# A change to a kernel

A Trainium2 kernel in raw Bass. Each change is traced through the code before it is run; then its result is given, and at the end why.

## The inputs

From the reference program:

~~~python
D_MODEL = 1024
BATCH = 1
SEQ = 1024
DEPTH = 2
N_A = DEPTH // 2
N_B = DEPTH - N_A
E_A = D_MODEL
CONV_WIDTH = 3
CONV_GROUPS = 16
N_HEADS = 8
QK_NOPE = 64
QK_ROPE = 32
V_HEAD = 64
KV_RANK = 256
Q_RANK = 384
E_B = N_HEADS * V_HEAD
ROPE_THETA = 10000.0
Q_BLOCK = 128
SOFTMAX_SCALE = 1.0 / math.sqrt(QK_NOPE + QK_ROPE)
EPS = 1e-6
kernel_name = "yoco_shortconv_mla_hybrid"
_drawn_inputs = setup_inputs
def setup_inputs(seed: int = 0) -> dict:
    key = jax.random.key(seed)
    ks = jax.random.split(key, 16)
    f32 = jnp.float32
    def w(k, shape, fan_in):
        return jax.random.normal(k, shape, f32) * (fan_in ** -0.5)
    def gain(k, shape):
        return 1.0 + 0.1 * jax.random.normal(k, shape, f32)
    x = jax.random.normal(ks[0], (BATCH, SEQ, D_MODEL), f32)
    positions = jnp.broadcast_to(jnp.arange(SEQ, dtype=jnp.int32), (BATCH, SEQ))
    return {
        "x": x,
        "positions": positions,
        "a_norm": gain(ks[1], (N_A, D_MODEL)),
        "a_w_in": w(ks[2], (N_A, D_MODEL, 4 * E_A), D_MODEL),
        "a_conv": w(ks[3], (N_A, CONV_WIDTH, E_A), CONV_WIDTH),
        "a_w_out": w(ks[4], (N_A, E_A, D_MODEL), E_A),
        "kv_norm": gain(ks[5], (D_MODEL,)),
        "w_dkv": w(ks[6], (D_MODEL, KV_RANK + QK_ROPE), D_MODEL),
        "ckv_norm": gain(ks[7], (KV_RANK,)),
        "w_ukv": w(ks[8], (KV_RANK, N_HEADS * (QK_NOPE + V_HEAD)), KV_RANK),
        "b_norm": gain(ks[9], (N_B, D_MODEL)),
        "b_w_in": w(ks[10], (N_B, D_MODEL, Q_RANK + E_B), D_MODEL),
        "b_q_norm": gain(ks[11], (N_B, Q_RANK)),
        "b_w_uq": w(ks[12], (N_B, Q_RANK, N_HEADS * (QK_NOPE + QK_ROPE)), Q_RANK),
        "b_w_out": w(ks[13], (N_B, E_B, D_MODEL), E_B),
        "final_norm": gain(ks[14], (D_MODEL,)),
    }
def setup_inputs(seed=0):
    import zlib
    import numpy as np
    out = dict(_drawn_inputs(seed))
    spreads = {}
    factors = {'kv_norm': 6.12, 'ckv_norm': 6.095, 'b_norm': 6.09, 'b_q_norm': 8.0}
    for name, (base, spread) in spreads.items():
        noise = np.random.default_rng([zlib.crc32(name.encode()), seed]).standard_normal(out[name].shape)
        drawn = base * np.exp(spread * noise) if base else spread * noise
        out[name] = __import__('jax').numpy.asarray(drawn.astype(out[name].dtype))
    for name, factor in factors.items():
        out[name] = (out[name] * factor).astype(out[name].dtype)
    return out
~~~

## The kernel

This version passes the check below. Parts that the changes do not touch are left out, as marked.

~~~python
from contextlib import ExitStack
import numpy as np
import concourse.bass as bass
from concourse import mybir
F32 = mybir.dt.float32
F32R = mybir.dt.float32r
BF16 = mybir.dt.bfloat16
I32 = mybir.dt.int32
ALU = mybir.AluOpType
ACT = mybir.ActivationFunctionType
AX_X = mybir.AxisListType.X
P = 128
S = 1024
D = 1024
KC = D // P
TB = S // P
HALF = 512
CONV_WIDTH = 3
HEADS = 8
PAIRS = HEADS // 2
NOPE, ROPE, VH = 64, 32, 64
RH = ROPE // 2
KV_RANK, Q_RANK = 256, 384
CKV, CQ = KV_RANK // P, Q_RANK // P
GC = HEADS * VH // P
SCALE = 1.0 / float(np.sqrt(np.float64(NOPE + ROPE)))
EPS = 1e-6
# ... lines 28 to 58 left out
def trunk(nc, x, positions, a_norm, a_w_in, a_conv, a_w_out, kv_norm, w_dkv, ckv_norm, w_ukv,
          b_norm, b_w_in, b_q_norm, b_w_uq, b_w_out, final_norm, const, out):
    x_d = x.rearrange("a (t p) d -> p (a t) d", p=P)
    out_d = out.rearrange("a (t p) d -> p (a t) d", p=P)
# ... lines 63 to 68 left out
    w_bo_d = b_w_out.rearrange("a (k p) n -> p (a k) n", p=P)
    x2_d = nc.dram_tensor("x2_scratch", [S, D], F32, kind="Internal").ap()
    x2_d = x2_d.rearrange("(t p) d -> p t d", p=P)
    with ExitStack() as ctx:
        def sem(name):
            return ctx.enter_context(nc.semaphore(name))
# ... lines 75 to 87 left out
        ssq = const_sb("ssq", [P, 2 * TB])
        msq = const_sb("msq", [P, 2 * TB])
        rms = const_sb("rms", [P, 2 * TB])
# ... lines 91 to 96 left out
        def at(name, kib, shape, dt=F32):
            return nc.alloc_sbuf_tensor_at(name, shape, dt, offset=arena + kib * K)
# ... lines 99 to 148 left out
        rs_wide = at("rs_wide", 88, [P, TB, 2, VH])
        gs = at("gs", 92, [P, S])
        og = at("og", 112, [P, GC, S])
        u_raw = at("u_raw", 64, [P, 10, P])
# ... lines 153 to 166 stand in the diff
        ones = cst[:, C_ONE:C_ONE + 1]
        ps = ctx.enter_context(nc.psum_tensor("ps", [P, 4, 2 * HALF], F32))
        s_ident = sem("identity_in")
        s_ga = sem("a_norm_in")
# ... lines 171 to 221 left out
        s_pjv = sem("proj_evac_dve")
        s_sphi = sem("split_hi")
        s_splo = sem("split_lo")
        s_s = sem("scores_done")
# ... lines 226 to 228 left out
        s_t = sem("p_transposed")
# ... lines 230 to 236 left out
        s_og = sem("og_done")
        s_ogh = sem("og_hi")
        s_ogl = sem("og_lo")
        s_wb = [sem("wb_in0"), sem("wb_in1")]
# ... lines 241 to 247 stand in the diff
        s_fm = sem("final_ms_half")
        s_fms = sem("final_ms")
        s_fr = sem("final_rsqrt")
        s_y = sem("y_normed")
        s_out = [sem("out_written0"), sem("out_written1")]
# ... lines 253 to 255 left out
        b_tiles += [("b", c * P, g_b) for c in range(CQ + GC)]
# ... lines 257 to 265 left out
        def tile_done(n):
            return n + 3
        def slot_free(n):
            return n + 1
# ... lines 270 to 275 stand in the diff
            def load_w_in(j, t, part):
                sp.dma_start(raw[:, t % 2], w_in_d[:, :, bass.ds(j * P + (part * D - P), P)]
                             ).then_inc(s_raw[t % 2], 16)
            def rows(n, source):
                return g_rows[G_OFF[n]:G_OFF[n] + source.shape[0], :], source
            sp.dma_start(cst[:, C_ID:C_ID + P], const[:, C_ID:C_ID + P]).then_inc(s_ident, 16)
            sp.dma_start(*rows(0, a_norm.rearrange("a (k p) -> (a k) p", p=P))).then_inc(s_ga, 16)
            load_w_in(1, 0, 1)
            for t in range(4):
                sp.dma_start(x_in[:, t, :], x_d[:, t, :]).then_inc(s_x[t], 16)
            load_w_in(1, 1, 2)
            for t in range(4, TB):
                sp.dma_start(x_in[:, t, :], x_d[:, t, :]).then_inc(s_x[t], 16)
            others = [rows(1, kv_norm.rearrange("(k p) -> k p", p=P)),
# ... lines 290 to 295 left out
            for dst, src in others:
                sp.dma_start(dst, src).then_inc(s_const, 16)
            for t, part in ((2, 3), (3, 0)):
                sp.wait_ge(s_wlo, slot_free(t))
                load_w_in(1, t, part)
            with sp.Fori(2, KC + 1) as j:
                for t, part in enumerate((1, 2, 3, 0)):
                    sp.wait_ge(s_wlo, slot_free(4 * j + (t - 4)))
                    load_w_in(j, t, part)
            with sp.Fori(1, KC // 2 + 1) as i:
                for t in range(2):
                    sp.wait_ge(s_wlo, slot_free(2 * i + (OUT0 + t - 2)))
                    sp.dma_start(raw[:, t], w_out_d[:, :, bass.ds(i * 2 * P + (t - 2) * P, P)]
                                 ).then_inc(s_raw[t], 16)
            def load_b(e):
                kind, col, _ = b_tiles[e]
                n = B0 + e
                sp.wait_ge(s_wlo, slot_free(n))
                dst = raw[:, n % 2]
                if kind == "rope":
                    cols = [(0, col, ROPE), (ROPE, col + RH, RH), (ROPE + RH, col, RH)]
# ... lines 317 to 319 left out
                else:
                    src = w_dkv_d if kind == "dkv" else w_b_d
                    sp.dma_start(dst, src[:, :, col:col + P]).then_inc(s_raw[n % 2], 16)
            def write_x2(t):
                sp.wait_ge(s_x2s, t + 1)
                sp.dma_start(x2_d[:, t, :], x2_st[t % 2][:]).then_inc(s_x2w[t % 2], 16)
            load_b(0)
            load_b(1)
            sp.wait_ge(s_tile, tile_done(B0 - 1))
            sp.dma_start(pos_i[:], positions[0:1, :].broadcast_to([P, S])).then_inc(s_pos, 16)
# ... lines 330 to 334 left out
            def load_pair(c):
                per = NOPE + ROPE
                for odd, base_col in ((0, 0), (1, P // 2)):
# ... lines 338 to 340 left out
                    for to, frm, m in parts:
                        sp.dma_start(u_raw[:, odd * CQ:(odd + 1) * CQ, to:to + m],
                                     w_uq_d[:, :, bass.ds(c * 2 * per + odd * per + frm, m)]
                                     ).then_inc(s_u, 16)
                for what in range(2):
                    for odd in range(2):
                        sp.dma_start(u_raw[:, 2 * CQ + what * CKV:2 * CQ + (what + 1) * CKV,
                                           odd * NOPE:(odd + 1) * NOPE],
                                     w_ukv_d[:, :, bass.ds(c * 4 * NOPE + (2 * odd + what) * NOPE, NOPE)]
                                     ).then_inc(s_u, 16)
            load_pair(0)
            sp.wait_ge(s_clo, CKV + CQ)
            sp.dma_start(g_f[:], final_norm.rearrange("(a d) -> a d", a=1).broadcast_to([P, D])
                         ).then_inc(s_gf, 16)
# ... lines 355 to 418 stand in the diff
                for half in halves:
                    if half == 1 and mid is not None:
                        mid()
                    cols = slice(half * HALF, (half + 1) * HALF)
                    for k in range(nk):
                        if before is not None and half == halves[0]:
                            before(k)
                        for i, (w, z) in enumerate(((wh, xh), (wh, xl), (wl, xh))):
                            mm = nc.tensor.matmul(dst[:, cols], w(k), z(k, cols),
                                                  start=(k == 0 and i == 0),
                                                  stop=(k == nk - 1 and i == 2))
                return mm
# ... lines 431 to 434 left out
            def widened(dst, wide):
                for t in range(TB):
                    mm = nc.tensor.transpose(dst[:, t * P:(t + 1) * P], wide[:, t, :], ident)
                return mm
            def square_sums(dst, of, first):
                for t in range(TB):
                    mm = nc.tensor.matmul(dst[:, first + t:first + t + 1], of[:, t * P:(t + 1) * P],
# ... lines 442 to 449 left out
            def x_units(first, last):
                for u in range(first, last):
# ... lines 452 to 455 left out
                    for t in range(4):
                        if k == 0:
                            pe.wait_ge(s_x[4 * half + t], 16)
                        mm = nc.tensor.transpose(bank[:, t * P:(t + 1) * P],
                                                 x_in[:, 4 * half + t, k * P:(k + 1) * P], ident)
                    mm.then_inc(s_xtp, 1)
# ... lines 462 to 510 left out
            def stream_back(t):
                if t >= 1:
                    pe.wait_ge(s_x2s, t)
                for k in range(KC):
                    mm = nc.tensor.transpose(ps[:, 3, k * P:(k + 1) * P],
# ... lines 516 to 520 left out
            def rotated_key():
                pe.wait_ge(s_kr, 1)
                pe.wait_ge(s_cn, CKV + CQ)
                for half in range(2):
                    mm = nc.tensor.matmul(ps[:, 3, half * HALF:(half + 1) * HALF],
# ... lines 526 to 548 left out
            def project(name, c, bank):
                dst = ps[:, bank // 2, bank % 2 * HALF:(bank % 2 + 1) * HALF]
                half = int(name[-1])
                cols = slice(half * HALF, (half + 1) * HALF)
                if name[0] == "r":
                    for t in range(4):
                        mm = nc.tensor.transpose(dst[:, t * P:(t + 1) * P],
                                                 rs_wide[:, 4 * half + t].rearrange("p a b -> p (a b)"),
                                                 ident)
                elif name[:2] == "vt":
                    for t in range(4):
                        kb = 4 * half + t
                        mm = nc.tensor.transpose(dst[:, t * P:(t + 1) * P],
                                                 v_t[:, kb * P:(kb + 1) * P], ident)
                else:
                    first, nk = {"qe": (0, CQ), "qo": (CQ, CQ), "k": (2 * CQ, CKV),
                                 "v": (2 * CQ + CKV, CKV)}[name[:-1]]
                    for k in range(nk):
# ... lines 567 to 569 left out
                        for i, (w, z) in enumerate(passes):
                            mm = nc.tensor.matmul(dst, w[:, first + k, :], z,
                                                  start=(k == 0 and i == 0),
                                                  stop=(k == nk - 1 and i == 2))
                mm.then_inc(s_pj, 1)
            def scores(h, g, q):
                width = (g + 1) * 2 * P
                qs = slice((2 * g + q) * P, (2 * g + q + 1) * P)
                for at0 in range(0, width, HALF):
                    w = min(HALF, width - at0)
                    dst = ps[:, q, at0:at0 + w]
                    last = at0 + w == width
                    for i, (a, b) in enumerate(((q_h, k_h), (q_h, k_l), (q_l, k_h))):
                        mm = nc.tensor.matmul(dst, a[h][:, qs], b[h][:, at0:at0 + w],
                                              start=(i == 0), stop=(i == 2 and not last))
                    if last:
                        mm = nc.tensor.matmul(ps[:, q, width - 2 * P:width], identb[:], maskb[:, q, :],
                                              start=False, stop=True)
                mm.then_inc(s_s, 1)
# ... lines 589 to 591 left out
            for i, name in enumerate(PROJ):
                if i >= 4:
                    was = PROJ[i - 4]
                    if was in BY_ACT:
                        pe.wait_ge(s_pja, act_count(None, was))
                    else:
                        pe.wait_ge(s_pjv, dve_count(None, was))
                if name == "qe0":
                    pe.wait_ge(s_clo, CKV + CQ)
                if name == "vt0":
                    pe.wait_ge(s_pja, act_count(None, "v1"))
                project(name, None, PRO_BANKS[i % 4])
            pe.wait_ge(s_ev, evacuated(LAST))
            pe.wait_ge(s_splo, split_done(0, "qe"))
            pe.wait_ge(s_krlo, 2)
            scores(0, 3, 0)
# ... lines 608 to 613 stand in the diff
                    if i == 0:
                        pe.wait_ge(s_exp, 16 * c + (2 * step + 2))
                    pe.wait_ge(s_tl, 20 * c + (n + 1))
                    for j in range(2):
                        for q in range(2):
                            kb = 2 * i + j
                            mm = nc.tensor.transpose(
                                ps[:, 2, (n % 2) * HALF + (2 * j + q) * P:
                                   (n % 2) * HALF + (2 * j + q + 1) * P],
                                prob[q][:, kb * P:(kb + 1) * P], ident)
                    mm.then_inc(s_t, 1)
                def score(step, q):
                    nxt = next_scores(step, last)
                    if nxt is not None:
                        nh, ng, number = nxt
                        if q == 0 and step == 3:
                            pe.wait_ge(s_splo, split_done(c, "qo"))
                        if q == 0 and step == 7:
                            pe.wait_ge(s_splo, 6 + split_done(c, "qe"))
                        pe.wait_ge(s_exp, 16 * c + (number + q - 1))
                        scores(nh, ng, q)
                def times_v(step):
                    h, g = STEPS[step]
                    pe.wait_ge(s_o, 8 * c + (step + 1))
                    pe.wait_ge(s_splo, split_done(c, "vo" if h else "ve"))
                    for kb in range(2 * g + 2):
                        if kb % 2 == 0:
                            pe.wait_ge(s_tl, 20 * c + (2 + t_before(step) + kb // 2 + 1))
                        for part in (pt_h[step % 2], pt_l[step % 2]):
                            mm = nc.tensor.matmul(ps[:, 3, 0:2 * P], vv[h][:, kb, :], part[:, kb, :],
                                                  start=(kb == 0 and part is pt_h[step % 2]),
# ... lines 645 to 654 stand in the diff
                            pe.wait_ge(s_pja, act_count(c, was))
                        else:
                            pe.wait_ge(s_pjv, dve_count(c, was, last))
                    if name == "k0":
                        pe.wait_ge(s_ulo, c + 2)
                    if name == "vt0":
                        pe.wait_ge(s_pja, act_count(c, "v1"))
                    project(name, c, 7)
                for step, (_, g) in enumerate(STEPS):
                    before, after = units_of(step, last)
# ... lines 665 to 676 left out
                    if step == 7:
                        times_v(step)
                    for name in after[1:]:
                        unit(name)
# ... lines 681 to 706 stand in the diff
                return nc.scalar.activation(dst, src, ACT.Copy, **more)
            def weight_hi(n, slot):
                act.wait_ge(s_tile, slot_free(n))
                copy(w_h[:, slot], raw[:, slot]).then_inc(s_whi, 1)
            act.wait_ge(s_gtp, 1)
            copy(gt[:, 0:KC], ps[:, 2, 0:KC]).then_inc(s_gt, 1)
            def x_hi(u):
                half, k = u // KC, u % KC
                bank = ps[:, 2 + u % 4 // 2, u % 2 * HALF:(u % 2 + 1) * HALF]
                act.wait_ge(s_xtp, u + 1)
                copy(act_h[:, k, half * HALF:(half + 1) * HALF], bank).then_inc(s_xhi, 1)
# ... lines 718 to 725 left out
            for t in range(TB):
                nc.scalar.activation(junk[:, t, :], x_in[:, t, :], ACT.Square,
                                     accum_out=ssq[:, t:t + 1]).then_inc(s_xsq, 1)
# ... lines 729 to 731 left out
            copy(gt[:, KC:], ps[:, 2, KC:G_ROWS]).then_inc(s_gt, 1)
            act.wait_ge(s_rt, 1)
            copy(r_bc[:], ps[:, 3]).then_inc(s_rsb, 1)
# ... lines 735 to 740 left out
            with act.Fori(0, KC) as j:
# ... lines 742 to 748 left out
                copy(y_h[:, j, :], cv[:]).then_inc(s_yhi, 1)
            def stream(i, t, last):
# ... lines 751 to 758 left out
                copy(act_h[:, m, :], xt[:, m, :]).then_inc(s_x2hi, 1)
# ... lines 760 to 811 left out
            copy(k_h[0][NOPE:P, :], ps[NOPE:P, 3]).then_inc(s_krhi, 1)
            copy(k_h[1][0:NOPE, :], ps[0:NOPE, 3]).then_inc(s_krhi, 1)
            def proj_evac(name, c):
# ... lines 815 to 819 left out
                act.wait_ge(s_pj, pj_count(c, name))
                if c is not None and name == "k0":
                    act.wait_ge(s_splo, split_done(c, "ko"))
                if c is not None and name == "vt0":
                    act.wait_ge(s_splo, split_done(c, "vo"))
                if name[:2] == "vt":
                    dst = v_f[:, 4 * half:4 * half + 4, :].rearrange("p a b -> p (a b)")
                else:
                    dst = (k_f if name[0] == "k" else v_t)[:, half * HALF:(half + 1) * HALF]
                copy(dst, src).then_inc(s_pja, 1)
            def split_hi(what):
                odd = 1 if what[1] == "o" else 0
                rows = slice(NOPE, P) if odd else slice(0, NOPE)
# ... lines 833 to 839 left out
            for name in PROJ:
                proj_evac(name, None)
                if name == "k1":
                    act.wait_ge(s_pja, act_count(None, "k1"))
                    split_hi("ke")
                if name == "qe1":
                    act.wait_ge(s_pjv, dve_count(None, "qe1"))
# ... lines 847 to 858 left out
            act.wait_ge(s_pja, act_count(None, "vt1"))
            split_hi("ve")
            def attention(c, last):
                def o_low(step):
                    act.wait_ge(s_pv, 8 * c + (step + 1))
# ... lines 864 to 870 stand in the diff
                        n = t_before(step) + i
                        act.wait_ge(s_t, 20 * c + (n + 1))
                        copy(pt_h[step % 2][:, 2 * i:2 * i + 2, :].rearrange("p a b -> p (a b)"),
                             ps[:, 2, n % 2 * HALF:(n % 2 + 1) * HALF]).then_inc(s_th, 1)
                    nxt = next_scores(step, last)
                    def next_exp(q):
                        number = nxt[2]
                        if q == 0:
                            act.wait_ge(s_t, 20 * c + (t_before(step) + g + 1))
# ... lines 880 to 882 left out
                    for i in range(min(2, g + 1)):
                        hi(i)
                    for name in before:
                        proj_evac(name, c)
                    for i in range(2, g + 1):
# ... lines 888 to 890 left out
                        hi(i)
                    if step == 0:
                        if not last:
                            act.wait_ge(s_u, 192 * c + 384)
                            act.wait_ge(s_pj, 12 * c + 10)
                            copy(u_h[:], u_raw[:]).then_inc(s_uhi, 1)
# ... lines 897 to 902 stand in the diff
                    if step == 3 and not last:
                        act.wait_ge(s_s, 16 * c + 8)
                        act.wait_ge(s_pja, act_count(c, "k1"))
                        split_hi("ke")
                    if step == 4 and not last:
                        act.wait_ge(s_pjv, dve_count(c, "qe1"))
                        split_hi("qe")
# ... lines 910 to 937 stand in the diff
            attention(PAIRS - 1, True)
            for t in range(TB):
                for half in range(2):
                    cols = slice(half * HALF, (half + 1) * HALF)
                    n = 2 * t + half
# ... lines 943 to 949 stand in the diff
            def rsqrt(first, n, waited):
                pool.wait_ge(s_ms, waited)
                nc.gpsimd.tensor_tensor(rms[:, first:first + n], msq[:, first:first + n],
                                        cst[:, C_POW:C_POW + 1].broadcast_to([P, n]),
                                        ALU.pow).then_inc(s_pow, 1)
            def weight_gain(n, fill, slot, gain):
                pool.wait_ge(s_raw[slot], fill)
                nc.gpsimd.tensor_tensor(raw[:, slot], raw[:, slot],
                                        gain.unsqueeze(2).broadcast_to([P, KC, P]), ALU.mult
# ... lines 959 to 980 left out
            def split_lo(what, number):
                odd = 1 if what[1] == "o" else 0
                rows = slice(NOPE, P) if odd else slice(0, NOPE)
                pool.wait_ge(s_sphi, number + 1)
                if not isinstance(number, int) or number > 0:
                    pool.wait_ge(s_splo, number)
                if what[0] == "q":
                    dst, src, hi = q_l[odd][:], q_f[odd][:], q_h[odd][:]
                elif what[0] == "k":
                    dst, src, hi = k_l[odd][rows, :], k_f[rows, :], k_h[odd][rows, :]
                else:
                    dst, src = vv[odd][:, :, VH:2 * VH], v_f[:, :, odd * VH:(odd + 1) * VH]
                    hi = vv[odd][:, :, 0:VH]
                nc.gpsimd.tensor_tensor(dst, src, hi.bitcast(F32), ALU.subtract).then_inc(s_splo, 1)
            for number, what in enumerate(("ke", "qe", "ve")):
                split_lo(what, number)
            def widen(c, done):
                pool.wait_ge(s_rr, c + 1)
                pool.wait_ge(s_splo, done)
# ... lines 1000 to 1025 left out
        def _(dve):
            tt, ts, stt = nc.vector.tensor_tensor, nc.vector.tensor_scalar, nc.vector.scalar_tensor_tensor
# ... lines 1028 to 1043 left out
            def x_lo(u):
                half, k = u // KC, u % KC
                cols = slice(half * HALF, (half + 1) * HALF)
# ... lines 1047 to 1138 left out
            rows = slice(0, 2 * ROPE)
# ... lines 1140 to 1154 left out
            def rotary_tables():
# ... lines 1156 to 1160 left out
                tt(zk[:], zk[:], tq[1][rows, :], ALU.mult).then_inc(s_kr, 1)
# ... lines 1162 to 1196 left out
            tt(u_l[:], u_raw[:], u_h[:].bitcast(F32), ALU.subtract).then_inc(s_ulo, 1)
            evacuate(8)
            for k in range(CQ):
# ... lines 1200 to 1203 left out
                tt(cq_l[k][:], zc[:, CKV + k, :], cq_h[:, k, :].bitcast(F32), ALU.subtract
                   ).then_inc(s_clo, 1)
            evacuate(9)
            dve.wait_ge(s_krhi, 2)
            tt(k_l[0][NOPE:P, :], ps[NOPE:P, 3], k_h[0][NOPE:P, :].bitcast(F32), ALU.subtract
               ).then_inc(s_krlo, 1)
# ... lines 1210 to 1215 stand in the diff
                cols = slice(half * HALF, (half + 1) * HALF)
                bank = PRO_BANKS[PROJ.index(name) % 4] if c is None else 7
                src = ps[:, bank // 2, bank % 2 * HALF:(bank % 2 + 1) * HALF]
                dve.wait_ge(s_pj, pj_count_last(name) if last else pj_count(c, name))
                if name[0] == "r":
                    tt(gs[:, cols], src, gate[:, c, cols], ALU.mult).then_inc(s_pjv, 1)
                    return
                odd = 1 if name[1] == "o" else 0
                if c is not None and half == 0:
                    dve.wait_ge(s_splo, split_done(c, "qo" if odd else "qe"))
                tt(q_f[odd][:, cols], src, tq[odd][:, cols], ALU.mult).then_inc(s_pjv, 1)
            for name in PROJ:
                proj_evac(name, None)
            def row_max(number, c, step, q):
                slot = 2 * (step % 2) + q
                g = STEPS[step % 8][1]
                dve.wait_ge(s_s, 16 * c + (number + 1))
# ... lines 1233 to 1235 left out
                ts(smaxn[:, slot:slot + 1], smax[:, slot:slot + 1], -SCALE, None, ALU.mult
# ... lines 1237 to 1239 left out
            def attention(c, last):
                def o_add(step):
                    h, g = STEPS[step]
                    if step == 0:
                        dve.wait_ge(s_og, c + 1)
                    dve.wait_ge(s_om, 8 * c + (step + 1))
                    tt(o_t[h * VH:(h + 1) * VH, g * 2 * P:(g + 1) * 2 * P], ps[0:VH, 3, 0:2 * P],
# ... lines 1247 to 1254 stand in the diff
                    def lo(i):
                        n = t_before(step) + i
                        dve.wait_ge(s_th, 20 * c + (n + 1))
                        dst = pt_l[step % 2][:, 2 * i:2 * i + 2, :].rearrange("p a b -> p (a b)")
                        hi = pt_h[step % 2][:, 2 * i:2 * i + 2, :].rearrange("p a b -> p (a b)")
                        tt(dst, ps[:, 2, n % 2 * HALF:(n % 2 + 1) * HALF], hi.bitcast(F32),
                           ALU.subtract).then_inc(s_tl, 1)
# ... lines 1262 to 1266 left out
                    if nxt is not None:
                        row_max(nxt[2], c, step + 1, 0)
                        row_max(nxt[2] + 1, c, step + 1, 1)
                    for name in before:
                        proj_evac(name, c, last)
                    for i in range(2, g + 1):
                        lo(i)
# ... lines 1274 to 1287 stand in the diff
                        proj_evac(name, c, last)
                if last:
# ... lines 1290 to 1326 stand in the diff
_INS = ["x", "positions", "a_norm", "a_w_in", "a_conv", "a_w_out", "kv_norm", "w_dkv", "ckv_norm",
        "w_ukv", "b_norm", "b_w_in", "b_q_norm", "b_w_uq", "b_w_out", "final_norm"]
def kernel(**inputs):
    import concourse.bacc as bacc
# ... lines 1331 to 1343 left out
~~~

## The check

Each version is built for the chip and then run in the instruction-level simulator with its race detector on. The run must end, and the outputs must be finite and agree with the reference within bounds. A version can fail by a data race, a semaphore race, a deadlock, NaN or inf, wrong values, a read of memory that it has not written, or a refusal by the build. The simulator fills memory that was never written with NaN and refuses most reads of bytes that still belong to an earlier tile.

## Change 1, to the kernel above

~~~diff
--- before.py
+++ after.py
@@ -153,14 +153,15 @@
         u_h = at("u_h", 69, [P, 10, P], F32R)
         u_l = at("u_l", 74, [P, 10, P], F32R)
         o_lo = at("o_lo", 180, [VH, 2 * P])
-        og_h = at("og_h", 0, [P, GC, S], F32R)
-        og_l = at("og_l", 16, [P, GC, S], F32R)
+        og_h = at("og_h", 188, [P, GC - 1, S], F32R)
+        og_l = at("og_l", 160, [P, GC - 1, S], F32R)
+        og_h3 = at("og_h3", 0, [P, S], F32R)
+        og_l3 = at("og_l3", 4, [P, S], F32R)
         wb_raw = [at("wb_raw0", 205, [P, D]), at("wb_raw1", 209, [P, D])]
         wb_h = at("wb_h", 140, [P, GC, D], F32R)
         wb_l = at("wb_l", 64, [P, GC, D], F32R)
         g_f = at("g_f", 128, [P, D])
-        x2_r = [at("x2_r0", 48, [P, D]), at("x2_r1", 52, [P, D])]
-        x3 = [at("x3_0", 40, [P, D]), at("x3_1", 44, [P, D])]
+        x3 = [at(f"x3_{t}", o, [P, D]) for t, o in enumerate((132, 136, 156, 172, 201, 213, 176, 112))]
         x3_sq = at("x3_sq", 56, [P, D])
         y_out = [at("y_out0", 32, [P, D]), at("y_out1", 36, [P, D])]
         ident = cst[:, C_ID:C_ID + P]
@@ -241,7 +242,9 @@
         s_wbh = sem("wb_hi")
         s_wbl = sem("wb_lo")
         s_gf = sem("gf_in")
-        s_x2r = [sem("x2_read0"), sem("x2_read1")]
+        s_x2r = [sem(f"x2_read{t}") for t in range(TB)]
+        s_f = sem("early_product")
+        s_fx = sem("early_added")
         s_fin = sem("last_product")
         s_x3 = sem("x3_done")
         s_x3q = sem("x3_squared")
@@ -270,6 +273,43 @@
         def evacuated(n):
             return n + 5
         CONSTS = 6
+        STEPS = [(h, g) for h in range(2) for g in (3, 0, 2, 1)]
+        UNITS = {1: (["k0"], ["k1"]), 2: (["v0"], ["qe0"]), 3: ([], ["qe1"]), 4: (["v1"], ["qo0"]),
+                 5: ([], ["vt0"]), 6: (["qo1"], ["vt1"]), 7: ([], ["r0", "r1"])}
+        EARLY = 4
+        LAST_UNITS = {3: ([], ["f0"]), 4: (["f1"], ["f2"]), 5: (["f3"], ["f4"]),
+                      6: (["f5"], ["f6"]), 7: (["f7"], ["r0", "r1"])}
+        LAST_ORDER = (4, 5, 0, 6, 1, 7, 2, 3)
+        PROJ = [u for s in range(1, 7) for part in UNITS[s] for u in part]
+        ORDER = PROJ + ["r0", "r1"]
+        BY_ACT = ("k0", "k1", "v0", "v1", "vt0", "vt1")
+        BY_DVE = ("qe0", "qe1", "qo0", "qo1", "r0", "r1")
+        PRO_BANKS = (2, 3, 4, 5)
+        def units_of(step, last):
+            return (LAST_UNITS if last else UNITS).get(step, ([], []))
+        def pj_count(c, name):
+            if c is None:
+                return PROJ.index(name) + 1
+            return 12 * c + (10 + ORDER.index(name) + 1)
+        def pj_count_last(name):
+            return 10 + 12 * (PAIRS - 1) + ("r0", "r1").index(name) + 1
+        def act_count(c, name):
+            return BY_ACT.index(name) + 1 if c is None else 6 * c + (6 + BY_ACT.index(name) + 1)
+        SPLITS = ("ke", "qe", "ve", "ko", "vo", "qo")
+        def dve_count(c, name, last=False):
+            if c is None:
+                return BY_DVE.index(name) + 1
+            if last:
+                return 4 + 6 * (PAIRS - 1) + ("r0", "r1").index(name) + 1
+            return 6 * c + (4 + BY_DVE.index(name) + 1)
+        def next_scores(step, last):
+            if step < 7:
+                return STEPS[step + 1] + (2 * (step + 1),)
+            return None if last else STEPS[0] + (16,)
+        def t_before(step):
+            return sum(g + 1 for _, g in STEPS[:step])
+        def split_done(c, what):
+            return 6 * c + (SPLITS.index(what) + 1)
         block = ctx.enter_context(nc.Block())
         @block.sync
         def _(sp):
@@ -355,64 +395,39 @@
             with sp.Fori(0, PAIRS - 1) as c:
                 sp.wait_ge(s_ulo, c + 1)
                 load_pair(c + 1)
+            def load_wb(k):
+                sp.dma_start(wb_raw[k % 2][:], w_bo_d[:, k, :]).then_inc(s_wb[k % 2], 16)
+            def load_x2(t):
+                sp.dma_start(x3[t][:], x2_d[:, t, :]).then_inc(s_x2r[t], 16)
             sp.wait_ge(s_pj, 10 + 12 * (PAIRS - 1))
-            for k in range(GC):
-                if k >= 2:
-                    sp.wait_ge(s_wbl, k - 1)
-                sp.dma_start(wb_raw[k % 2][:], w_bo_d[:, k, :]).then_inc(s_wb[k % 2], 16)
+            load_wb(0)
+            load_wb(1)
             for w in s_x2w:
                 sp.wait_ge(w, 16 * TB // 2)
-            sp.wait_ge(s_t, 20 * PAIRS)
-            def write_out(t):
-                sp.wait_ge(s_y, t + 1)
-                sp.dma_start(out_d[:, t, :], y_out[t % 2][:]).then_inc(s_out[t % 2], 16)
-            for t in range(TB):
-                if t >= 2:
-                    sp.wait_ge(s_x3, 2 * (t - 1))
-                sp.dma_start(x2_r[t % 2][:], x2_d[:, t, :]).then_inc(s_x2r[t % 2], 16)
-                if t >= 2:
-                    write_out(t - 2)
-            write_out(TB - 2)
+            for t in (4, 5, 2, 3):
+                load_x2(t)
+            sp.wait_ge(s_pjv, 4 + 6 * (PAIRS - 1))
+            load_x2(0)
+            load_x2(1)
+            for k in range(2, GC):
+                sp.wait_ge(s_wbl, k - 1)
+                load_wb(k)
+            sp.wait_ge(s_splo, split_done(PAIRS - 1, "vo"))
+            load_x2(6)
+            sp.wait_ge(s_ogl, 1)
+            load_x2(7)
+            def write_out(i):
+                sp.wait_ge(s_y, i + 1)
+                sp.dma_start(out_d[:, LAST_ORDER[i], :], y_out[i % 2][:]).then_inc(s_out[i % 2], 16)
+            for i in range(TB - 1):
+                write_out(i)
             for half in range(2):
                 cols = slice(half * HALF, (half + 1) * HALF)
                 sp.wait_ge(s_y, TB + half)
-                sp.dma_start(out_d[:, TB - 1, cols], y_out[(TB - 1) % 2][:, cols]
+                sp.dma_start(out_d[:, LAST_ORDER[-1], cols], y_out[(TB - 1) % 2][:, cols]
                              ).then_inc(s_out[(TB - 1) % 2], 16)
             sp.wait_ge(s_out[0], 16 * TB // 2)
             sp.wait_ge(s_out[1], 16 * (TB // 2 + 1))
-        STEPS = [(h, g) for h in range(2) for g in (3, 0, 2, 1)]
-        UNITS = {1: (["k0"], ["k1"]), 2: (["v0"], ["qe0"]), 3: ([], ["qe1"]), 4: (["v1"], ["qo0"]),
-                 5: ([], ["vt0"]), 6: (["qo1"], ["vt1"]), 7: ([], ["r0", "r1"])}
-        PROJ = [u for s in range(1, 7) for part in UNITS[s] for u in part]
-        ORDER = PROJ + ["r0", "r1"]
-        BY_ACT = ("k0", "k1", "v0", "v1", "vt0", "vt1")
-        BY_DVE = ("qe0", "qe1", "qo0", "qo1", "r0", "r1")
-        PRO_BANKS = (2, 3, 4, 5)
-        def units_of(step, last):
-            return UNITS.get(step, ([], [])) if not last or step == 7 else ([], [])
-        def pj_count(c, name):
-            if c is None:
-                return PROJ.index(name) + 1
-            return 12 * c + (10 + ORDER.index(name) + 1)
-        def pj_count_last(name):
-            return 10 + 12 * (PAIRS - 1) + ("r0", "r1").index(name) + 1
-        def act_count(c, name):
-            return BY_ACT.index(name) + 1 if c is None else 6 * c + (6 + BY_ACT.index(name) + 1)
-        SPLITS = ("ke", "qe", "ve", "ko", "vo", "qo")
-        def dve_count(c, name, last=False):
-            if c is None:
-                return BY_DVE.index(name) + 1
-            if last:
-                return 4 + 6 * (PAIRS - 1) + ("r0", "r1").index(name) + 1
-            return 6 * c + (4 + BY_DVE.index(name) + 1)
-        def next_scores(step, last):
-            if step < 7:
-                return STEPS[step + 1] + (2 * (step + 1),)
-            return None if last else STEPS[0] + (16,)
-        def t_before(step):
-            return sum(g + 1 for _, g in STEPS[:step])
-        def split_done(c, what):
-            return 6 * c + (SPLITS.index(what) + 1)
         @block.tensor
         def _(pe):
             def products(dst, wh, wl, xh, xl, nk, before=None, halves=(0, 1), mid=None):
@@ -608,6 +623,16 @@
             pe.wait_ge(s_pja, 6)
             pe.wait_ge(s_pjv, 4)
             scores(0, 3, 1)
+            def last_products(dst, t, half, chunks, starts, stops):
+                rows = slice(t * P, (t + 1) * P)
+                cols = slice(half * HALF, (half + 1) * HALF)
+                for k in chunks:
+                    oh, ol = (og_h3, og_l3) if k == GC - 1 else (og_h[:, k, :], og_l[:, k, :])
+                    for i, (a, b) in enumerate(((oh, wb_h), (oh, wb_l), (ol, wb_h))):
+                        mm = nc.tensor.matmul(dst, a[:, rows], b[:, k, cols],
+                                              start=(starts and k == chunks[0] and i == 0),
+                                              stop=(stops and k == chunks[-1] and i == 2))
+                return mm
             def attention(c, last):
                 def turn(step, i):
                     n = t_before(step) + i
@@ -645,10 +670,23 @@
                                                   stop=(kb == 2 * g + 1 and part is pt_l[step % 2]))
                     mm.then_inc(s_pv, 1)
                 def unit(name):
+                    if name[0] == "f":
+                        n = int(name[1:])
+                        if n == 0:
+                            pe.wait_ge(s_wbl, GC - 1)
+                            pe.wait_ge(s_ogl, GC - 1)
+                            pe.wait_ge(s_pjv, 6 * c + 4)
+                        else:
+                            pe.wait_ge(s_fx, n)
+                        last_products(ps[:, 3, HALF:], n // 2, n % 2, range(GC - 1), True, True
+                                      ).then_inc(s_f, 1)
+                        return
                     if name == "r0":
                         pe.wait_ge(s_rsw, c + 1)
-                    if name == "k0" or (last and name == "r0"):
+                    if name == "k0":
                         pe.wait_ge(s_pjv, 6 * c + 4)
+                    elif last and name == "r0":
+                        pe.wait_ge(s_fx, 2 * EARLY)
                     else:
                         was = ORDER[ORDER.index(name) - 1]
                         if was in BY_ACT:
@@ -681,26 +719,19 @@
             with pe.Fori(0, PAIRS - 1) as c:
                 attention(c, False)
             attention(PAIRS - 1, True)
-            def last_products(t, half, chunks):
-                rows = slice(t * P, (t + 1) * P)
-                cols = slice(half * HALF, (half + 1) * HALF)
-                for k in chunks:
-                    for i, (a, b) in enumerate(((og_h, wb_h), (og_h, wb_l), (og_l, wb_h))):
-                        mm = nc.tensor.matmul(ps[:, t % 2, cols], a[:, k, rows], b[:, k, cols],
-                                              start=(k == 0 and i == 0),
-                                              stop=(k == GC - 1 and i == 2))
-                return mm
             pe.wait_ge(s_wbl, GC)
-            pe.wait_ge(s_ogl, GC - 1)
-            for t in range(2):
+            for i in range(2):
                 for half in range(2):
-                    last_products(t, half, range(GC - 1))
+                    last_products(ps[:, i, half * HALF:(half + 1) * HALF], LAST_ORDER[i], half,
+                                  range(GC - 1), True, False)
             pe.wait_ge(s_ogl, GC)
-            for t in range(TB):
+            for i, t in enumerate(LAST_ORDER):
+                some = i < 2 or t < EARLY
                 for half in range(2):
-                    if t >= 2:
-                        pe.wait_ge(s_x3, 2 * (t - 2) + half + 1)
-                    last_products(t, half, range(GC) if t >= 2 else (GC - 1,)).then_inc(s_fin, 1)
+                    if i >= 2:
+                        pe.wait_ge(s_x3, 2 * (i - 2) + half + 1)
+                    last_products(ps[:, i % 2, half * HALF:(half + 1) * HALF], t, half,
+                                  (GC - 1,) if some else range(GC), i >= 2, True).then_inc(s_fin, 1)
         @block.scalar
         def _(act):
             def copy(dst, src, **more):
@@ -864,7 +895,10 @@
                     copy(o_lo[:], ps[VH:P, 3, 0:2 * P]).then_inc(s_om, 1)
                 def og_hi(k):
                     act.wait_ge(s_og, k + 2)
-                    copy(og_h[:, k, :], og[:, k, :]).then_inc(s_ogh, 1)
+                    copy(og_h3[:] if k == GC - 1 else og_h[:, k, :], og[:, k, :]).then_inc(s_ogh, 1)
+                def wb_hi(k):
+                    act.wait_ge(s_wb[k % 2], 16 * (k // 2 + 1))
+                    copy(wb_h[:, k, :], wb_raw[k % 2][:]).then_inc(s_wbh, 1)
                 for step, (h, g) in enumerate(STEPS):
                     before, after = units_of(step, last)
                     def hi(i):
@@ -897,6 +931,9 @@
                         act.wait_ge(s_pja, 6 * c + 6)
                         split_hi("ko")
                         split_hi("vo")
+                        if last:
+                            og_hi(0)
+                            og_hi(1)
                     if step == 1:
                         act.wait_ge(s_pjv, 6 * c + 4)
                         split_hi("qo")
@@ -910,28 +947,28 @@
                     if step == 7 and not last:
                         act.wait_ge(s_pja, act_count(c, "vt1"))
                         split_hi("ve")
-                    if last and 1 <= step <= GC:
-                        k = step - 1
-                        act.wait_ge(s_wb[k % 2], 16 * (k // 2 + 1))
-                        copy(wb_h[:, k, :], wb_raw[k % 2][:]).then_inc(s_wbh, 1)
+                    if last and step == 1:
+                        wb_hi(0)
+                        wb_hi(1)
+                    if last and step == 3:
+                        wb_hi(2)
+                    if last and step == 5:
+                        wb_hi(3)
                     if nxt is not None and g != 3:
                         next_exp(0)
                         if step == 7:
                             o_low(6)
                         next_exp(1)
-                    if last and step == 7:
-                        act.wait_ge(s_s, 16 * PAIRS)
-                        og_hi(0)
+                    if last and step == 2:
+                        og_hi(2)
                     if 1 <= step < 7 or (last and step == 7):
                         o_low(step - 1)
                     for name in after:
                         proj_evac(name, c)
-                    if last and step == 7:
-                        og_hi(1)
                     if step == 7:
                         o_low(step)
                     if last and step == 7:
-                        og_hi(2)
+                        act.wait_ge(s_s, 16 * PAIRS)
                         og_hi(3)
             with act.Fori(0, PAIRS - 1) as c:
                 attention(c, False)
@@ -943,7 +980,7 @@
                     act.wait_ge(s_x3, n + 1)
                     if n >= 2:
                         act.wait_ge(s_x3q, n - 1)
-                    nc.scalar.activation(x3_sq[:, cols], x3[t % 2][:, cols], ACT.Square,
+                    nc.scalar.activation(x3_sq[:, cols], x3[LAST_ORDER[t]][:, cols], ACT.Square,
                                          accum_out=ssq[:, n:n + 1]).then_inc(s_x3q, 1)
         @block.gpsimd
         def _(pool):
@@ -1210,6 +1247,13 @@
             tt(k_l[1][0:NOPE, :], ps[0:NOPE, 3], k_h[1][0:NOPE, :].bitcast(F32), ALU.subtract
                ).then_inc(s_krlo, 1)
             def proj_evac(name, c, last=False):
+                if name[0] == "f":
+                    n = int(name[1:])
+                    part = x3[n // 2][:, n % 2 * HALF:(n % 2 + 1) * HALF]
+                    dve.wait_ge(s_f, n + 1)
+                    dve.wait_ge(s_x2r[n // 2], 16)
+                    tt(part, part, ps[:, 3, HALF:], ALU.add).then_inc(s_fx, 1)
+                    return
                 if name not in BY_DVE:
                     return
                 half = int(name[-1])
@@ -1247,8 +1291,8 @@
                        o_lo[:], ALU.add).then_inc(s_o, 1)
                 def og_lo(k):
                     dve.wait_ge(s_ogh, k + 1)
-                    tt(og_l[:, k, :], og[:, k, :], og_h[:, k, :].bitcast(F32), ALU.subtract
-                       ).then_inc(s_ogl, 1)
+                    hi, to = (og_h3[:], og_l3[:]) if k == GC - 1 else (og_h[:, k, :], og_l[:, k, :])
+                    tt(to, og[:, k, :], hi.bitcast(F32), ALU.subtract).then_inc(s_ogl, 1)
                 for step, (h, g) in enumerate(STEPS):
                     nxt = next_scores(step, last)
                     before, after = units_of(step, last)
@@ -1274,14 +1318,13 @@
                     if step == 0 and not last:
                         dve.wait_ge(s_uhi, c + 2)
                         tt(u_l[:], u_raw[:], u_h[:].bitcast(F32), ALU.subtract).then_inc(s_ulo, 1)
-                    if last and step == 7:
-                        og_lo(0)
+                    if last and step in (1, 2, 3):
+                        dve.wait_ge(s_splo, split_done(c, "qo"))
+                        og_lo(step - 1)
                     if step >= 1:
                         o_add(step - 1)
                     for name in after[:1]:
                         proj_evac(name, c, last)
-                    if last and step == 7:
-                        og_lo(1)
                     if step == 7:
                         o_add(step)
                     for name in after[1:]:
@@ -1290,37 +1333,35 @@
                     dve.wait_ge(s_pjv, dve_count(c, "r1", last))
                     dve.wait_ge(s_o, 8 * c + 9)
                     tt(og[:, c, :], o_t[:], gs[:], ALU.mult).then_inc(s_og, 1)
-                    og_lo(2)
                     og_lo(3)
             dve.wait_ge(s_gsilu, GC)
             with dve.Fori(0, PAIRS - 1) as c:
                 attention(c, False)
             attention(PAIRS - 1, True)
-            def normed(t, cols):
-                dve.wait_ge(s_fr, t + 1)
-                if t == 0:
+            def normed(i, cols):
+                dve.wait_ge(s_fr, i + 1)
+                if i == 0:
                     dve.wait_ge(s_gf, 16)
-                if t >= 2:
-                    dve.wait_ge(s_out[t % 2], 16 * (t // 2))
-                stt(y_out[t % 2][:, cols], x3[t % 2][:, cols], rms[:, t:t + 1], g_f[:, cols],
+                if i >= 2:
+                    dve.wait_ge(s_out[i % 2], 16 * (i // 2))
+                stt(y_out[i % 2][:, cols], x3[LAST_ORDER[i]][:, cols], rms[:, i:i + 1], g_f[:, cols],
                     ALU.mult, ALU.mult).then_inc(s_y, 1)
-            for t in range(TB):
-                dve.wait_ge(s_x2r[t % 2], 16 * (t // 2 + 1))
-                if t >= 2:
-                    dve.wait_ge(s_y, t - 1)
+            dve.wait_ge(s_fx, 2 * EARLY)
+            for i, t in enumerate(LAST_ORDER):
+                dve.wait_ge(s_x2r[t], 16)
                 for half in range(2):
                     cols = slice(half * HALF, (half + 1) * HALF)
-                    dve.wait_ge(s_fin, 2 * t + half + 1)
-                    tt(x3[t % 2][:, cols], x2_r[t % 2][:, cols], ps[:, t % 2, cols], ALU.add
+                    dve.wait_ge(s_fin, 2 * i + half + 1)
+                    tt(x3[t][:, cols], x3[t][:, cols], ps[:, i % 2, cols], ALU.add
                        ).then_inc(s_x3, 1)
-                    if t >= 1 and half == 0:
-                        normed(t - 1, slice(0, D))
-                dve.wait_ge(s_x3q, 2 * t + 1)
-                ts(msq[:, 0:1], ssq[:, 2 * t:2 * t + 1], 1.0 / D, EPS, ALU.mult, ALU.add
+                    if i >= 1 and half == 0:
+                        normed(i - 1, slice(0, D))
+                dve.wait_ge(s_x3q, 2 * i + 1)
+                ts(msq[:, 0:1], ssq[:, 2 * i:2 * i + 1], 1.0 / D, EPS, ALU.mult, ALU.add
                    ).then_inc(s_fm, 1)
-                dve.wait_ge(s_x3q, 2 * t + 2)
-                dve.wait_ge(s_fm, t + 1)
-                stt(msq[:, 1:2], ssq[:, 2 * t + 1:2 * t + 2], 1.0 / D, msq[:, 0:1], ALU.mult, ALU.add
+                dve.wait_ge(s_x3q, 2 * i + 2)
+                dve.wait_ge(s_fm, i + 1)
+                stt(msq[:, 1:2], ssq[:, 2 * i + 1:2 * i + 2], 1.0 / D, msq[:, 0:1], ALU.mult, ALU.add
                     ).then_inc(s_fms, 1)
             normed(TB - 1, slice(0, HALF))
             normed(TB - 1, slice(HALF, D))
~~~

### Trace

1. Hunks in order.
   - Buffers: `og_h` moves to 188..200 KiB and `og_l` to 160..172, three chunks each. `og_h3` is 0..4 and `og_l3` 4..8. `x2_r` goes, and `x3` becomes eight 4 KiB tiles at 132, 136, 156, 172, 201, 213, 176, 112.
   - Semaphores: eight `s_x2r`, plus `s_f` and `s_fx`.
   - Tables move ahead of the block, with `LAST_UNITS`, `EARLY`, `LAST_ORDER` added.
   - SP: x2 loads go early into `x3`, and outputs follow `LAST_ORDER`.
   - PE: f0..f7 write `ps[:, 3, HALF:]` during the last pair, and the tail is reordered.
   - ACT: `og_hi` and `wb_hi` move earlier, and the square reads `x3[LAST_ORDER[t]]`.
   - DVE: f evacuation added, `og_lo` at steps 1 to 3, tail adds in place.

2. Overlaps among printed tiles. `wb_h` is 140..156, so `x3[2]` 156..160 abuts it. `og_l` ends at 172 where `x3[3]` begins. `x3[6]` is 176..180 and `o_lo` starts at 180. `x3[4]` ends at 205 where `wb_raw0` begins, and `wb_raw1` ends at 213 where `x3[5]` begins. `g_f` 128..132 abuts `x3[0]`. The one printed overlap is `x3[7]` 112..116 with `og[:, 0, :]`. SP holds that load with `sp.wait_ge(s_ogl, 1)`. `og_lo(0)` is the last reader of that chunk and itself waited for `og_hi(0)` through `s_ogh`. That overlap is ordered.

3. Does 217 KiB fit? The passing code already reaches 213 plus `arena`. The value of `arena` and the other tiles near the top are left out, so the total cannot be formed. The Trainium skill's SBUF page gives 224 KiB active with about 208 usable after descriptor scratch, a figure that printed tile already passes. This stays a modest risk.

4. Older tenants of the new addresses (declarations left out). Tiles 4, 5, 2, 3 load after `s_pj` >= 46, when every projection of pair 2 has read its operands. Tiles 0 and 1 also wait `s_pjv` >= 22, pair 2's last DVE evacuation. Tile 6 waits for "vo" of the last pair. `og_lo` waits for "qo", the last of the six splits. `og_hi(0)` follows the last pair's `split_hi("vo")` on ACT. The graded waits match tenants dying at those points, but the tenants themselves are not visible.

5. x2 in DRAM: both `s_x2w` reach 64 before any `load_x2`. Each `s_x2r[t]` takes one DMA, so 16 means landed, and no semaphore is shared by two loads in flight.

6. wb stream. SP loads 0 and 1. ACT step 1 copies both. The load for k=2 waits `s_wbl` 1 and k=3 waits 2, so `wb_raw` slots are free. Could Pool hold `s_wbl` behind the last `widen`? Pool's order is left out. The old ACT step 3 also needed load 2, hence `s_wbl` >= 1, and old step 4 needed `s_wbl` >= 2, both before the last exponentials. So Pool's first two subtractions cannot sit behind row sums. The third is presumably in the same loop. f0 needs `s_wbl` >= 3, supplied after ACT's `wb_hi(2)` at step 3.

7. The og chain. Pair c leaves `s_og` at c+2. On ACT, `og_hi(0)` waits 2 and `og_hi(1)` 3 in step 0, and `og_hi(2)` waits 4 in step 2. All three come from pairs already finished on DVE. `s_ogh` therefore rises in chunk order, and `og_lo(0..2)` at DVE steps 1, 2, 3 wait 1, 2, 3. DVE step 1 waits for "qo". ACT issues that split in step 1 needing `s_pjv` 22, already met, and step 1's transposes, whose `lo` precedes `og_lo` on DVE. No cycle appears.

8. PE at f0, step 3: it waits `s_wbl` 3, `s_ogl` 3, `s_pjv` 22. `og_lo(2)` sits before `o_add(2)` on DVE, so it does not depend on `times_v(2)` wherever the left-out lines put that. ACT's `wb_hi(2)` comes before its `next_exp` and needs only step 3's transposes. Does anything there need PE work after f0? `row_max` for step 4 needs `score(3, ..)`, whose position is left out. An "after" unit following the scores is consistent with the "before"/"after" split on DVE.

9. f1..f7: each waits `s_fx` >= n. DVE evacuates f0 in step 3, f1 and f2 in 4, f3 and f4 in 5, f5 and f6 in 6, f7 in 7, the same order PE issues. f7 waits 7, which f6 in step 6 supplies. r0 waits 8, then r1 waits r0's `s_pjv`. Bank 7 is thus written by PE only after DVE's read. `times_v` uses columns 0..255 of `ps[:, 3]`, bank 6. The PSUM page faults two engines on the same bank and quadrant, and these are different banks.

10. ACT also receives the f names in `proj_evac`. Its filter is left out, but it already gets "qe0" and must skip what is not `BY_ACT`. The added operation has one PSUM and one SBUF input, legal on VectorE.

11. Does the tail overwrite scores still being read? PE now waits only `s_wbl` 4 before writing `ps[:, 0]` and `ps[:, 1]`. Earlier, turn(7, 0) waited `s_exp` >= 48+16 = 64, so all the exponentials, both last ones included, had finished reading banks 0..3, with their row maxima before them. `s_ogl` 3 was met at f0. Ordered.

12. Accumulation flags. i=0,1 are t=4,5: chunks 0..2 with starts True and stops False, then chunk 3 with starts False, which adds. i=2 is t=0, early: chunk (3,) with starts True, because k equals `chunks[0]`. i=3 is t=6: all four chunks, started. i=7 is t=3, early. Early tiles hold x2 plus chunks 0..2 in `x3`, and the tail adds chunk 3. Each chunk counts once for every t.

13. `og_hi(3)` writes 0..4 after `s_s` 64: 2 + 48 + 14 = 64, so every score is done. `og_l3` follows through `s_ogh` 4. PE then waits `s_ogl` 4.

14. Tail on DVE. `dve.wait_ge(s_fx, 8)` orders the second read-modify-write of the early tiles, the same-engine hazard the VectorE page warns of. The removed `s_y` wait guarded a two-slot `x3` that no longer exists. `normed(i-1)` waits `s_fr` i, chained through squares from `s_x3`. It also keeps Pool's read of `msq` ahead of the next write.

15. Outputs: seven whole tiles then two halves. `s_y` reaches 9. `s_out[0]` gets 4×16 = 64 and `s_out[1]` 5×16 = 80, equal to the final waits. Column i of `rms` pairs with `LAST_ORDER[i]` in ACT, DVE and SP alike.

16. Weighing. No printed line breaks. The riskiest new accesses are the early writes at 201, 213 and 188..200, covered by `sp.wait_ge(s_pj, 10 + 12 * (PAIRS - 1))` and by ACT's order after pair 2's evacuations. The remaining doubt is unseen tenants (a race) and the top of SBUF (a refusal). A pass is forecast.

Verdict before the run: it passes the check (chance of passing: 77 in 100).

### Result

The version passed the check.

## Why change 1 passed

A near version deadlocked:

~~~text
DeadlockException: Deadlock detected!
simulate(): machine quiescent with 9 timeline(s) still parked — deadlock:
  Core 0: DVE waits for PE, PE waits for DVE.
  The program has branches, so an instruction said to be still to come may never run.
  Core 0: DVE is stuck at I-4432 (EventSemaphore, just before kernel.py:1255): early_product (Sem193) is 0 and must be >= 1. PE I-2521 (Matmult, kernel.py:632) would add 1, but comes 9 instructions after I-2512, where PE is stuck; 7 more instructions would add to it.
[cut]
~~~

From that version to this one:

~~~diff
--- before.py
+++ after.py
@@ -1319,11 +1319,11 @@
                         dve.wait_ge(s_uhi, c + 2)
                         tt(u_l[:], u_raw[:], u_h[:].bitcast(F32), ALU.subtract).then_inc(s_ulo, 1)
+                    if last and step in (1, 2, 3):
+                        dve.wait_ge(s_splo, split_done(c, "qo"))
+                        og_lo(step - 1)
                     if step >= 1:
                         o_add(step - 1)
                     for name in after[:1]:
                         proj_evac(name, c, last)
-                    if last and step in (1, 2, 3):
-                        dve.wait_ge(s_splo, split_done(c, "qo"))
-                        og_lo(step - 1)
                     if step == 7:
                         o_add(step)
~~~

The easiest place to break was last-pair step 3, where PE and DVE depend on each other.

- On PE, `unit("f0")` waits `pe.wait_ge(s_ogl, GC - 1)`, that is 3, before its products raise `s_f`.
- On DVE, `proj_evac("f0")` waits `dve.wait_ge(s_f, n + 1)`, that is 1.
- Steps 1 and 2 leave `s_ogl` at 2. The third increment is `og_lo(2)`, issued by DVE in step 3.

In this version `og_lo(step - 1)` stands above `for name in after[:1]:`, so the third increment is issued before DVE waits for f0.

The near version had it below that loop. DVE stopped with `early_product` 0, needing 1. PE stopped at I-2512, 9 instructions before I-2521, which would add it. An f product is 3 chunks times 3 matmuls, 9 in all, and the "7 more instructions" match f1 to f7. PE's blocked wait is not named; it is likely `s_ogl` at 2.

The deciding rule comes from the code: an increment another engine needs must not sit behind a wait on that engine's answer. The message confirms it.

On a chip. No chip run of this version is shown, and a pass in the simulator leaves that open.

The trace in hindsight. The forecast was right. Steps 7 to 9 held the deciding facts, but none set `og_lo(2)` against DVE's own f0 wait. Step 8 compared it only with `o_add(2)`, so the cycle was not closed explicitly.

- Step 1, "`og_hi` and `wb_hi` move earlier": false in part. Of the wb copies only chunk 1 moves earlier, from step 2 to step 1; chunks 0 and 2 stay in steps 1 and 3, and chunk 3 moves later, from step 4 to step 5. `og_hi(3)` stays in step 7.
- Step 2, "The one printed overlap": false. `wb_l` 64..80 also covers `u_raw` 64..69, `u_h` 69..74 and `u_l` 74..79. The `s_pj` >= 46 wait before the wb loads orders PE's projection reads ahead.
- Step 8, "needs only step 3's transposes": false. `wb_hi(2)` also waits `s_wb[0]` >= 32.

Steps 3, 4, 6, 8 and 10 rested partly on left-out lines. The pass settles, for the checker, space, unseen tenants, Pool order and the ACT filter.

To carry over. When work is moved earlier so that one engine waits on another within the same step, list both engines' program order there. Check that each increment the first needs stands above the second's wait for its result.
